# A change to a kernel

A Trainium2 kernel in Tile for eight cores. Each change is traced through the code before it is run; then its result is given, and at the end why.

## The inputs

From the reference program:

~~~python
D_MODEL = 1024
BATCH = 1
SEQ = 1024
DEPTH = 1
CHUNK = 64
Q_BLOCK = 128
EPS = 1e-6
DA_HEADS = 8
DA_HEAD_DIM = 64
DA_WIDTH = DA_HEADS * 2 * DA_HEAD_DIM
ROPE_THETA = 10000.0
ML_HEADS = 4
ML_WIDTH = D_MODEL
ML_HEAD_DIM = ML_WIDTH // ML_HEADS
CONV_WIDTH = 4
D_FF = 2816
FFN_RES = 0.5
N_MOD = 9
kernel_name = "hybrid_diffattn_mlstm_macaron_adaln"
~~~

The reference program's inputs, by name, type and shape, before any split over the cores:

~~~text
x: bfloat16 [1, 1024, 1024]
c: bfloat16 [1, 1024]
w_ada: bfloat16 [1, 1024, 9216]
b_ada: bfloat16 [1, 9216]
g_ff1: bfloat16 [1, 1024]
w1_gate: bfloat16 [1, 1024, 2816]
w1_up: bfloat16 [1, 1024, 2816]
w1_down: bfloat16 [1, 2816, 1024]
g_mix: bfloat16 [1, 1024]
w_in: bfloat16 [1, 1024, 7168]
lambda_q1: bfloat16 [1, 64]
lambda_k1: bfloat16 [1, 64]
lambda_q2: bfloat16 [1, 64]
lambda_k2: bfloat16 [1, 64]
g_subln: bfloat16 [1, 128]
conv_w: bfloat16 [1, 4, 1024]
conv_b: bfloat16 [1, 1024]
w_mq: bfloat16 [1, 4, 256, 256]
w_mk: bfloat16 [1, 4, 256, 256]
w_mv: bfloat16 [1, 4, 256, 256]
w_if: bfloat16 [1, 3, 4, 256, 8]
b_if: bfloat16 [1, 8]
ml_skip: bfloat16 [1, 1024]
g_mlnorm: bfloat16 [1, 1024]
w_proj_a: bfloat16 [1, 1024, 1024]
w_proj_b: bfloat16 [1, 1024, 1024]
w_out: bfloat16 [1, 1024, 1024]
g_ff2: bfloat16 [1, 1024]
w2_gate: bfloat16 [1, 1024, 2816]
w2_up: bfloat16 [1, 1024, 2816]
w2_down: bfloat16 [1, 2816, 1024]
g_final: bfloat16 [1024]
~~~

## The kernel

This version passes the check below.

~~~python
import numpy as np
import ml_dtypes
from concourse import bass, mybir
from concourse.libnrt import PhysicalAddress, get_dma_mask_from_physical, logical_to_physical_core_id
F32, BF, I32 = mybir.dt.float32, mybir.dt.bfloat16, mybir.dt.int32
AF = mybir.ActivationFunctionType
OP = mybir.AluOpType
X = mybir.AxisListType.X
POOL = mybir.EngineType.Pool
GROUPS = [list(range(8))]
EPS = 1e-6
ds = bass.ds
def input_shard_spec():
    pair = ("core_a", "core_b")
    every = ("core_a", "core_b", "hbm")
    return {
        "x": (None, pair, None),
        "w1_gate": (None, None, "hbm"),
        "w1_up": (None, None, "hbm"),
        "w1_down": (None, "hbm", None),
        "w2_gate": (None, None, "hbm"),
        "w2_up": (None, None, "hbm"),
        "w2_down": (None, "hbm", None),
        "w_mq": (None, pair, None, None),
        "w_mk": (None, pair, None, None),
        "w_mv": (None, pair, None, None),
        "w_if": (None, None, pair, None, None),
        "conv_w": (None, None, every),
        "conv_b": (None, every),
        "ml_skip": (None, every),
    }
def _engine_masks(ps, pds):
    free = {pd: get_dma_mask_from_physical(ps, pd) for pd in pds}
    taken, got, per = 0, {}, 16 // len(pds)
    for pd in sorted(pds, key=lambda p: bin(free[p]).count("1")):
        mine = [e for e in range(16) if (free[pd] & ~taken) >> e & 1][:per]
        assert len(mine) == per, (ps, pds)
        got[pd] = sum(1 << e for e in mine)
        taken |= got[pd]
    return [got[pd] for pd in pds]
def _p2p(tc, cc, sem, legs):
    for arm in tc.SwitchCoreId([POOL], n=512):
        rank = arm.logical % 8
        base = arm.logical - rank
        sends = legs(rank)
        if not sends:
            continue
        pds = [logical_to_physical_core_id(base + r, arm.node_id_4, trn_type="TRN2") for r, _, _ in sends]
        if len(set(pds)) == len(pds) and len(pds) > 1:
            masks = _engine_masks(arm.pa.phys, pds)
        else:
            masks = [get_dma_mask_from_physical(arm.pa.phys, pd) for pd in pds]
        transfers = []
        for (r, s, d), pd, m in zip(sends, pds, masks):
            pa = PhysicalAddress.from_phys(pd)
            transfers.append(bass.RemoteDMATransfer(
                dma_engine_mask=m, srcs=[s],
                dsts=[bass.Dst(d, rid=pa.rid, pnc=pa.pnc, write_sem=sem.sem)]))
        cc.remote_dma_fused(transfers)
def _pair(tc, dst, src):
    with tc.collective(replica_groups=GROUPS, shared_outs=[dst], sems=1, alternate_barrier_sems=True) as cc:
        (r,) = cc.sems
        _p2p(tc, cc, r, lambda rk: [(rk ^ 1, src, dst)])
        cc.wait_inc(r, 16, acquire=[dst])
def _bcast(tc, dst, src, **pattern):
    with tc.collective(replica_groups=GROUPS, shared_outs=[dst], sems=1) as cc:
        (r,) = cc.sems
        inc = cc.remote_dma_broadcast_einops(dst, src, remote_sem=r, **pattern)
        cc.wait_inc(r, inc, acquire=[dst])
def _tables():
    inv = 10000.0 ** (-np.arange(0, 64, 2, dtype=np.float32) / 64)
    ang = np.arange(1024, dtype=np.float32)[:, None] * inv[None, :]
    c, s = np.cos(ang).T, np.sin(ang).T
    cos = np.concatenate([c, c, c, c], 0)
    sin = np.concatenate([-s, s, -s, s], 0)
    perm = np.zeros((128, 128), np.float32)
    for m in range(128):
        perm[m ^ 32, m] = 1.0
    maskb = np.zeros((128, 128), np.float32)
    maskb[:64, 64:] = -1e30
    misc = np.concatenate([perm, maskb, cos, sin], 1).astype(ml_dtypes.bfloat16)
    sel = np.zeros((8, 128, 2, 128), np.float32)
    for core in range(8):
        for r in range(8):
            for j in range(2):
                sel[core, r * 8 + 4 * j + core // 2, j, :] = 1.0
    return misc, sel.astype(ml_dtypes.bfloat16), np.eye(128).astype(ml_dtypes.bfloat16)
def kernel(tc, ins, outs):
    nc = tc.nc
    out = outs[0]
    v, s, g, pe, sp = nc.vector, nc.scalar, nc.gpsimd, nc.tensor, nc.sync
    pid = nc.partition_id()
    par = pid % 2
    own_row = par * 128
    oth_row = 128 - par * 128
    with (
        tc.sbuf_pool(name="cst", bufs=1) as cst,
        tc.sbuf_pool(name="wp", bufs=1) as wp,
        tc.sbuf_pool(name="act", bufs=1) as act,
        tc.sbuf_pool(name="rot", bufs=2) as rot,
        tc.psum_pool(name="ps", bufs=1) as psp,
    ):
        def mm(shape, dt=F32, name="mmt"):
            return psp.tile(shape, dt, name=name, tag="mm", bufs=2)
        def flp(shape, dt=F32, name="flt"):
            return psp.tile(shape, dt, name=name, tag="fl", bufs=1)
        def big(shape, dt=F32, name="bigt"):
            return psp.tile(shape, dt, name=name, tag="big", bufs=2)
        epst = cst.tile([128, 1], F32, name="epst")
        v.memset(epst[:], EPS)
        dummy = cst.tile([128, 1], F32, name="dummy")
        def preload(func, after):
            n = after.shape[0]
            s.activation(dummy[0:n, :], after, func, scale=0.0, bias=epst[0:n, :])
        preload(AF.Silu, epst[:])
        cT = cst.tile([128, 8], BF, name="cT")
        sp.dma_start(out=cT[:], in_=ins["c"][0].rearrange("(p k) -> p k", k=8))
        xt = act.tile([128, 2, 1024], BF, name="xt", tag="s1")
        sp.dma_start(out=xt[:, 0, :], in_=ins["x"][0, ds(own_row, 128), :])
        sp.dma_start(out=xt[:, 1, :], in_=ins["x"][0, ds(oth_row, 128), :])
        wa = wp.tile([128, 8, 9, 128], BF, name="wa", tag="wa")
        wav = ins["w_ada"][0].rearrange("(p k) n -> p k n", k=8)
        for k in range(0, 8, 4):
            sp.dma_start(out=wa[:, k:k + 4, 0:2, :].rearrange("p k m n -> p k (m n)"), in_=wav[:, k:k + 4, ds(pid * 256, 256)])
        misc_np, sel_np, id_np = _tables()
        misc_d = nc.inline_tensor(misc_np, name="misc_tab")
        sel_d = nc.inline_tensor(sel_np, name="sel_tab")
        id_d = nc.inline_tensor(id_np, name="id_tab")
        ident = cst.tile([128, 128], BF, name="ident")
        s.dma_start(out=ident[:], in_=id_d[:, :])
        vp = cst.tile([128, 128], BF, name="vp")
        g.memset(vp[:], 0.0)
        s.dma_start(out=vp[0:72, :], in_=ins["b_ada"][0].rearrange("(r n) -> r n", n=128))
        for i, nm in enumerate(("g_ff1", "g_mix", "g_ff2")):
            s.dma_start(out=vp[72 + 8 * i:80 + 8 * i, :], in_=ins[nm][0].rearrange("(r n) -> r n", n=128))
        g.dma_start(out=vp[96:104, :], in_=ins["g_final"].rearrange("(r n) -> r n", n=128))
        g.dma_start(out=vp[104:112, :], in_=ins["g_mlnorm"][0].rearrange("(r n) -> r n", n=128))
        g.dma_start(out=vp[112:113, :], in_=ins["g_subln"][:, :])
        g.dma_start(out=vp[113:117, :], in_=ins["conv_w"][0])
        g.dma_start(out=vp[117:118, :], in_=ins["conv_b"][:, :])
        g.dma_start(out=vp[118:119, :], in_=ins["ml_skip"][:, :])
        cuts = ((0, 256), (256, 640), (640, 1024), (1024, 1408))
        def hold(spots, gate, shape):
            v.tensor_copy(spots, gate.to_broadcast(shape) if len(shape) == 2 else gate.unsqueeze(2).to_broadcast(shape))
        def ffn_weights(pre, queue):
            gv = ins[pre + "_gate"][0].rearrange("(k p) n -> p k n", p=128)
            uv = ins[pre + "_up"][0].rearrange("(k p) n -> p k n", p=128)
            dv = ins[pre + "_down"][0].rearrange("(k p) n -> p k n", p=128)
            gu = []
            for i, (a, b) in enumerate(cuts):
                t = wp.tile([128, 2, 8, b - a], BF, name="%sgu%d" % (pre, i), tag="gu%d" % i)
                gu.append(t)
            def load_gu(i, gate=None):
                a, b = cuts[i]
                if gate is not None:
                    hold(gu[i][0:1, :, 0:8:2, 0], gate, [1, 2, 4])
                for k in range(0, 8, 2):
                    queue.dma_start(out=gu[i][:, 0, k:k + 2], in_=gv[:, k:k + 2, a:b])
                    queue.dma_start(out=gu[i][:, 1, k:k + 2], in_=uv[:, k:k + 2, a:b])
            wd = []
            def load_d():
                wd.append(wp.tile([128, 11, 1024], BF, name=pre + "d", tag="wd"))
                for c in (0, 512):
                    for a in range(11):
                        queue.dma_start(out=wd[0][:, a, c:c + 512], in_=dv[:, a, c:c + 512])
            return gu, wd, load_gu, load_d
        w1 = ffn_weights("w1", sp)
        for i in range(4):
            w1[2](i)
        def load_wa(lo, hi):
            n = (hi - lo) * 128
            for k in range(0, 8, 2):
                sp.dma_start(out=wa[:, k:k + 2, lo:hi, :].rearrange("p k m n -> p k (m n)"), in_=wav[:, k:k + 2, ds(lo * 1024 + pid * n, n)])
        load_wa(2, 5)
        w1[3]()
        load_wa(5, 9)
        wmq = wp.tile([128, 2, 256], BF, name="wmq")
        wmk = wp.tile([128, 2, 256], BF, name="wmk")
        wmv = wp.tile([128, 256], BF, name="wmv")
        wmvo = wp.tile([128, 2, 128], BF, name="wmvo")
        for t, nm in ((wmq, "w_mq"), (wmk, "w_mk")):
            sp.dma_start(out=t[:, 0, :], in_=ins[nm][0, 0, ds(own_row, 128), :])
            sp.dma_start(out=t[:, 1, :], in_=ins[nm][0, 0, ds(oth_row, 128), :])
        sp.dma_start(out=wmv[:], in_=ins["w_mv"][0, 0, ds(own_row, 128), :])
        sp.dma_start(out=wmvo[:, 0, :], in_=ins["w_mv"][0, 0, ds(own_row, 128), ds(own_row, 128)])
        sp.dma_start(out=wmvo[:, 1, :], in_=ins["w_mv"][0, 0, ds(oth_row, 128), ds(own_row, 128)])
        wif = wp.tile([128, 3, 2, 8], BF, name="wif")
        for j in range(3):
            sp.dma_start(out=wif[:, j, :, :], in_=ins["w_if"][0, j, 0].rearrange("(e p) g -> p e g", p=128))
        bif = cst.tile([8, 1], BF, name="bif")
        sp.dma_start(out=bif[:], in_=ins["b_if"][0].rearrange("(g o) -> g o", o=1))
        win = wp.tile([128, 8, 7, 128], BF, name="win", tag="win")
        winv = ins["w_in"][0].rearrange("(k p) n -> p k n", p=128)
        for j in (3, 0, 1, 2):
            for k in range(0, 8, 4):
                sp.dma_start(out=win[:, k:k + 4, j, :], in_=winv[:, k:k + 4, ds(pid * 128 + j * 1024, 128)])
        for k in range(0, 8, 2):
            sp.dma_start(out=win[:, k:k + 2, 4:7, :].rearrange("p k j n -> p k (j n)"), in_=winv[:, k:k + 2, ds(4096 + pid * 384, 384)])
        misc = cst.tile([128, 256], BF, name="misc")
        sp.dma_start(out=misc[:], in_=misc_d[:, 0:256])
        perm, maskb = misc[:, 0:128], misc[:, 128:256]
        sel = cst.tile([128, 2, 128], BF, name="sel")
        sp.dma_start(out=sel[:], in_=sel_d[ds(pid, 1)].rearrange("o p j n -> (o p) j n"))
        lamv = cst.tile([128, 4, 64], BF, name="lamv")
        for i, nm in enumerate(("lambda_q1", "lambda_k1", "lambda_q2", "lambda_k2")):
            sp.dma_start(out=lamv[:, i, :], in_=ins[nm][0].partition_broadcast(128))
        allone = cst.tile([128, 128], BF, name="allone")
        v.memset(allone[:], 1.0)
        onecol = cst.tile([128, 3], BF, name="onecol")
        for i, val in enumerate((1.0 / 1024, 1.0 / 256, 1.0 / 128)):
            v.memset(onecol[:, i:i + 1], val)
        e0 = cst.tile([128, 1], F32, name="e0")
        v.memset(e0[:], 0.0)
        v.memset(e0[0:1, :], 1.0)
        one1 = cst.tile([128, 1], F32, name="one1")
        v.memset(one1[:], 1.0)
        def rsqrt_newton(dst, src, scale=1.0):
            n = src.shape[-1]
            t, h, a = (rot.tile([128, n], F32, name="nw%d" % i, tag="nw%d_%d" % (i, n)) for i in range(3))
            v.tensor_scalar(t[:], src, scale, EPS, OP.mult, OP.add)
            v.tensor_scalar(h[:], src, -0.5 * scale, -0.5 * EPS, OP.mult, OP.add)
            v.tensor_scalar(a[:].bitcast(I32), t[:].bitcast(I32), 1, None, OP.logical_shift_right)
            v.tensor_scalar(dst.bitcast(I32), a[:].bitcast(I32), -1, 0x5F375A86, OP.mult, OP.add)
            for _ in range(2):
                v.tensor_tensor(a[:], dst, dst, OP.mult)
                v.tensor_tensor(a[:], a[:], h[:], OP.mult)
                v.scalar_tensor_tensor(dst, a[:], 1.5, dst, OP.add, OP.mult)
        def rsqrt_col(dst, src, nxt=AF.Silu):
            n = src.shape[0]
            t = rot.tile([n, 1], F32, name="rsc")
            s.activation(t[:], src, AF.Sqrt, bias=epst[0:n, :])
            v.reciprocal(dst, t[:])
            if nxt is not None:
                preload(nxt, t[:])
        def spread(out, col):
            d = rot.tile([128, 128], BF, name="spd")
            v.tensor_scalar(d[:], ident[:], col, None, OP.mult)
            pe.matmul(out, lhsT=allone[:], rhs=d[:], start=True, stop=True)
        sc = cst.tile([128, 8], BF, name="sc")
        s.activation(sc[:], cT[:], AF.Silu)
        ss = act.tile([128, 2], F32, name="ss")
        for t in range(2):
            junk = rot.tile([128, 1024], BF, name="junk", tag="wexp")
            if t == 0:
                s.activation(junk[:], xt[:, t, :], AF.Square, accum_out=ss[:, t:t + 1])
            else:
                v.scalar_tensor_tensor(junk[:], xt[:, t, :], 1.0, xt[:, t, :], OP.mult, OP.mult, accum_out=ss[:, t:t + 1])
        vpT = cst.tile([128, 128], F32, name="vpT")
        pt = mm([128, 128], BF)
        pe.transpose(pt[:], vp[:], ident[:])
        v.tensor_copy(vpT[:], pt[:])
        gff1, gmix, gff2, gfin, gml = (vpT[:, 72 + 8 * i:80 + 8 * i] for i in range(5))
        gsub, cw, cb, skp = vpT[:, 112:113], vpT[:, 113:117], vpT[:, 117:118], vpT[:, 118:119]
        mods = cst.tile([128, 9, 8], F32, name="mods")
        every_of = {lo: cst.tile([128, 8, n], F32, name="me%d" % lo) for lo, n in ((0, 2), (2, 3), (5, 4))}
        def modpart(lo, hi, nm, ps, send):
            n = hi - lo
            pm = ps([128, n])
            for m in range(n):
                for k in range(8):
                    pe.matmul(pm[:, m:m + 1], lhsT=wa[:, k, lo + m, :], rhs=sc[:, k:k + 1], start=k == 0, stop=k == 7)
            mine = cst.tile([128, n], F32, name=nm + "m")
            v.tensor_copy(mine[:], pm[:])
            every = every_of[lo]
            send(every[:], mine[:])
            v.tensor_tensor(mods[:, lo:hi, :].rearrange("p m r -> p (m r)"), every[:].rearrange("p r m -> p (r m)"),
                            vpT[:, lo * 8:hi * 8], OP.add)
        def warm(n, src):
            p = psp.tile([128, 512], F32, name="warm", tag="po", bufs=1)
            for _ in range(n):
                pe.matmul(p[:], lhsT=src[:, 0:128], rhs=src[:, 0:512], start=True, stop=True)
        modpart(0, 2, "ma", mm, lambda d, sr: _bcast(tc, d, sr, repeat="R p f -> S p R f"))
        warm(8, xt[:, 1, :])
        def scale_of(idx, gain, nm):
            t = cst.tile([128, 8], F32, name=nm)
            v.scalar_tensor_tensor(t[:], mods[:, idx, :], 1.0, gain, OP.add, OP.mult)
            return t
        A1 = scale_of(1, gff1, "A1")
        B1 = mods[:, 0, :]
        rs = act.tile([128, 2], F32, name="rs")
        rsqrt_newton(rs[:], ss[:], 1.0 / 1024)
        dr1 = rot.tile([128, 2, 128], BF, name="dr1", tag="dr")
        for i in range(2):
            v.tensor_scalar(dr1[:, i, :], ident[:], rs[:, i:i + 1], None, OP.mult)
        u1 = act.tile([128, 8, 256], BF, name="u1", tag="s3")
        for kk in range(0, 8, 4):
            pt = big([128, 4, 256])
            for k in range(4):
                for i in range(2):
                    pe.matmul(pt[:, k, i * 128:(i + 1) * 128], lhsT=xt[:, i, (kk + k) * 128:(kk + k + 1) * 128], rhs=dr1[:, i, :], start=True, stop=True)
            for k in range(4):
                if k % 2 == 0:
                    v.tensor_scalar(u1[:, kk + k, :], pt[:, k, :], A1[:, kk + k:kk + k + 1], B1[:, kk + k:kk + k + 1], OP.mult, OP.add)
                else:
                    s.activation(u1[:, kk + k, :], pt[:, k, :], AF.Identity, bias=B1[:, kk + k:kk + k + 1], scale=A1[:, kk + k:kk + k + 1])
        xT = act.tile([128, 8, 128], F32, name="xT", tag="s4")
        def gate_up(w, rhs_of, hid, n, lo, mid=None):
            for m in range(11):
                if m == 8 and mid is not None:
                    mid()
                ci = next(i for i, (a, b) in enumerate(cuts) if a <= m * 128 < b)
                o = m * 128 - cuts[ci][0]
                pg, pu = (mm, big)[m % 2]([128, n], name="pg"), (mm, big)[m % 2]([128, n], name="pu")
                for j, p in ((0, pg), (1, pu)):
                    for k in range(8):
                        pe.matmul(p[:], lhsT=w[0][ci][:, j, k, o:o + 128], rhs=rhs_of(k), start=k == 0, stop=k == 7)
                sl = rot.tile([128, n], BF, name="sl")
                s.activation(sl[:], pg[:], AF.Silu)
                v.tensor_tensor(hid[:, m, lo:lo + n], sl[:], pu[:], OP.mult)
        def down(w, hid, lo, done, other=None):
            wd = w[1][0]
            for mh in range(2):
                p = (big, mm)[mh]([128, 4, 64], name="pd")
                for m in range(4):
                    for k in range(11):
                        pe.matmul(p[:, m, :], lhsT=wd[:, k, (mh * 4 + m) * 128:(mh * 4 + m + 1) * 128],
                                  rhs=hid[:, k, lo:lo + 64], start=k == 0, stop=k == 10 and other is None)
                    if other is not None:
                        pe.matmul(p[:, m, :], lhsT=ident[:], rhs=other[:, mh * 4 + m, :], start=False, stop=True)
                done(slice(mh * 4, mh * 4 + 4), p)
        def wide(col):
            return col.unsqueeze(2).to_broadcast([128, col.shape[1], 64])
        def norm_half(h, hf, A, B, u, nxt):
            c = slice(hf * 64, hf * 64 + 64)
            sq = rot.tile([128, 8, 64], BF, name="sq", tag="P0")
            hA = rot.tile([128, 8, 64], BF, name="hA", tag="P1")
            for mh in range(2):
                a = slice(mh * 4, mh * 4 + 4)
                s.activation(sq[:, a, :], h[:, a, c], AF.Square)
            pm = flp([64, 1])
            for k in range(8):
                pe.matmul(pm[:], lhsT=sq[:, k, :], rhs=onecol[:, 0:1], start=k == 0, stop=k == 7)
            v.tensor_tensor(hA[:], h[:, :, c], wide(A), OP.mult)
            rc = rot.tile([64, 1], F32, name="rc")
            rsqrt_col(rc[:], pm[:], nxt)
            d = rot.tile([64, 64], BF, name="spd")
            v.tensor_scalar(d[:], ident[0:64, 0:64], rc[:], None, OP.mult)
            rstd = flp([128, 64])
            pe.matmul(rstd[:], lhsT=allone[0:64, :], rhs=d[:], start=True, stop=True)
            v.tensor_tensor(hA[:], hA[:], rstd[:].unsqueeze(1).to_broadcast([128, 8, 64]), OP.mult)
            v.tensor_tensor(u, hA[:], wide(B), OP.add)
        def residual(snd, rcv, hid, w, gate, resid, send, receive, res, ready):
            def to_send(hf):
                def f(a, p):
                    s.copy(snd[:, hf, a, :], p[:])
                return f
            def keep(hf):
                def f(a, p):
                    c = slice(hf * 64, hf * 64 + 64)
                    v.tensor_tensor(res[:, a, c], p[:], wide(gate[:, a]), OP.mult)
                    v.tensor_tensor(res[:, a, c], res[:, a, c], resid[:, a, c], OP.add)
                return f
            def flow():
                for hf in range(2):
                    down(w, hid, 128 + hf * 64, to_send(hf))
                    send(hf)
                    yield
                receive(0)
                for hf in range(2):
                    if hf == 0:
                        down(w, hid, 0, keep(0), rcv[:, 0])
                        receive(1)
                        yield
                        continue
                    down(w, hid, hf * 64, keep(hf), rcv[:, hf])
                    yield
            return flow()
        hid = act.tile([128, 11, 256], BF, name="hid", tag="hid")
        md = {}
        hg = cst.tile([128, 3, 8], F32, name="hg")
        B2, B3 = mods[:, 3, :], mods[:, 6, :]
        def late_mods(cc, sem):
            def send(d, sr):
                cc.remote_dma_broadcast_einops(d, sr, remote_sem=sem, repeat="R p f -> S p R f")
                cc.wait_inc(sem, 16, acquire=[d])
            modpart(5, 9, "mc", flp, send)
            md["A3"] = scale_of(7, gff2, "A3")
            for i in (1, 2):
                v.tensor_scalar(hg[:, i, :], mods[:, 2 + 3 * i, :], 0.5, None, OP.mult)
        def mixer_mods():
            modpart(2, 5, "mb", flp, lambda d, sr: _bcast(tc, d, sr, repeat="R p f -> S p R f"))
            md["A2"] = scale_of(4, gmix, "A2")
            v.tensor_scalar(hg[:, 0, :], mods[:, 2, :], 0.5, None, OP.mult)
        gate_up(w1, lambda k: u1[:, k, :], hid, 256, 0, mid=mixer_mods)
        preload(AF.Sqrt, hid[:, 10, 255:256])
        for kk in range(0, 8, 4):
            pt = flp([128, 4, 128], BF)
            for k in range(4):
                pe.transpose(pt[:, k, :], xt[:, 0, (kk + k) * 128:(kk + k + 1) * 128], ident[:])
            s.copy(xT[:, kk:kk + 4, :], pt[:])
        dg = cst.tile([128, 4, 128], BF, name="dg")
        for j in range(4):
            v.tensor_scalar(dg[:, j, :], ident[:], cw[:, j:j + 1], None, OP.mult)
        b8 = cst.tile([8, 1], F32, name="b8")
        v.tensor_scalar(b8[:], bif[:], 0.125, None, OP.mult)
        gsubs = cst.tile([128, 1], F32, name="gsubs")
        v.tensor_scalar(gsubs[:], gsub, 1.0 - 0.2, None, OP.mult)
        skh = cst.tile([128, 1], F32, name="skh")
        v.tensor_scalar(skh[:], skp, 0.5, None, OP.mult)
        gmh = cst.tile([128, 8], F32, name="gmh")
        v.tensor_scalar(gmh[:], gml, 0.5, None, OP.mult)
        gw = cst.tile([128, 2, 8], BF, name="gw")
        def gate_weights():
            wT = rot.tile([128, 3, 2, 128], BF, name="wT", tag="a", bufs=1)
            pt = flp([128, 6, 128], BF)
            for j, wt in enumerate((wmq[:, 0, :], wmk[:, 0, :], wmv[:])):
                for e in range(2):
                    pe.transpose(pt[:, 2 * j + e, :], wt[:, e * 128:(e + 1) * 128], ident[:])
            v.tensor_copy(wT[:].rearrange("p a b c -> p (a b) c"), pt[:])
            pgw = flp([128, 2, 8])
            for o, js in ((0, (0, 1)), (1, (2,))):
                for n, (j, e) in enumerate([(j, e) for j in js for e in range(2)]):
                    pe.matmul(pgw[:, o, :], lhsT=wT[:, j, e, :], rhs=wif[:, j, e, :], start=n == 0, stop=n == 2 * len(js) - 1)
            v.tensor_copy(gw[:], pgw[:])
        def pair_sends(cc, sem, dst, src):
            _p2p(tc, cc, sem, lambda rk: [(rk ^ 1, src, dst)])
        snd1 = act.tile([128, 2, 8, 64], BF, name="snd1", tag="snd")
        rcv1 = act.tile([128, 2, 8, 64], BF, name="rcv1", tag="rcv")
        h1 = act.tile([128, 8, 128], F32, name="h1", tag="s5")
        u2 = act.tile([128, 2, 8, 64], BF, name="u2", tag="u")
        uall = act.tile([128, 2, 8, 8, 64], BF, name="uall", tag="uall")
        with tc.collective(replica_groups=GROUPS, shared_outs=[rcv1[:], uall[:], every_of[5][:]], sems=5, alternate_barrier_sems=True) as cc:
            sm = cc.sems
            fl = residual(snd1, rcv1, hid, w1, hg[:, 0, :], xT,
                          lambda hf: pair_sends(cc, sm[hf], rcv1[:, hf], snd1[:, hf]),
                          lambda hf: cc.wait_inc(sm[hf], 16, acquire=[rcv1[:, hf]]), h1, None)
            next(fl)
            next(fl)
            A2 = md["A2"]
            gate_weights()
            for hf in range(2):
                next(fl)
                norm_half(h1, hf, A2, B2, u2[:, hf], AF.Silu if hf else None)
                cc.remote_dma_broadcast_einops(uall[:, hf], u2[:, hf], remote_sem=sm[2 + hf], repeat="R p k t -> S p R k t")
            warm(16, u2[:, 0].rearrange("p k t -> p (k t)"))
            for hf in range(2):
                cc.wait_inc(sm[2 + hf], 16, acquire=[uall[:, hf]])
            late_mods(cc, sm[4])
            A3 = md["A3"]
        def halves(tok):
            return tok.rearrange("p (r h t) -> p h r t", r=8, h=2)
        def proj(j, hf, p):
            for k in range(8):
                pe.matmul(p[:].rearrange("p (a b) -> p a b", a=8), lhsT=win[:, k, j, :],
                          rhs=uall[:, hf, :, k, :], start=k == 0, stop=k == 7)
        def by_rank(p):
            return p[:].rearrange("p (a b) -> p a b", a=8)
        pk = act.tile([128, 16 + 2048], BF, name="pk", tag="pk")
        v.memset(pk[:, 0:16], 0.0)
        prt = act.tile([128, 2048], BF, name="prt", tag="s1")
        xm, xc = pk[:, 16:1040], pk[:, 1040:2064]
        mix = act.tile([128, 2816], BF, name="mix", tag="hid")
        kz = mix[:, 0:2048].rearrange("p (a b) -> p a b", a=2)
        vt = act.tile([128, 8, 130], BF, name="vt")
        v.memset(vt[:, :, 128:130], 1.0)
        sc3 = wp.tile([128, 6144], BF, name="sc3", tag="gu3")
        qz = sc3[:, 0:2048].rearrange("p (a b) -> p a b", a=2)
        cosT, sinT = sc3[:, 2048:3072], sc3[:, 3072:4096]
        Mt = sc3[:, 4096:6144].bitcast(F32)
        scf = wp.tile([128, 3, 1024], F32, name="scf", tag="gu2")
        lf, Ft, at = scf[:, 0, :], scf[:, 1, :], scf[:, 2, :]
        scr = wp.tile([128, 11264], BF, name="scr", tag="wd")
        early = scr[:, 0:3072].rearrange("p (a b c) -> p a b c", a=8, b=3)
        skx = scr[:, 3072:4096].rearrange("p (a b) -> p a b", a=8)
        va = scr[:, 4096:5136].rearrange("p (a b) -> p a b", a=8)
        hT = scr[:, 9856:10880].rearrange("p (a b) -> p a b", a=8)
        ear = act.tile([128, 24, 128], BF, name="ear")
        skr = act.tile([128, 8, 128], BF, name="skr", tag="skr")
        sp.dma_start(out=sc3[:, 2048:4096], in_=misc_d[:, 256:2304])
        v.memset(qz[64:128, 0, :], 0.0)
        v.memset(qz[0:64, 1, :], 0.0)
        v.memset(kz[64:128, 0, :], 1.0)
        v.memset(kz[0:64, 1, :], 1.0)
        v.memset(va[:, :, 128:130], 1.0)
        def proj_xm(hf):
            p = mm([128, 512])
            proj(3, hf, p)
            v.tensor_copy(halves(xm)[:, hf], by_rank(p))
        def dense_weight(nm, tag, gate=None):
            t = wp.tile([128, 8, 1024], BF, name=nm + "_s", tag=tag)
            if gate is not None:
                hold(t[0:1, :, 0:1024:512], gate, [1, 8, 2])
            vw = ins[nm][0].rearrange("(k p) n -> p k n", p=128)
            for c in (0, 512):
                for k in range(8):
                    sp.dma_start(out=t[:, k, c:c + 512], in_=vw[:, k, c:c + 512])
            return t
        def conv(n):
            p = mm([128, 512])
            for j in range(4):
                pe.matmul(p[:], lhsT=dg[:, j, :], rhs=pk[:, 13 + j + n * 512:13 + j + n * 512 + 512], start=j == 0, stop=j == 3)
            s.activation(xc[:, n * 512:(n + 1) * 512], p[:], AF.Silu, bias=cb)
        def qk(j, hf):
            sca = (0.125, 1.0)[j]
            raw = rot.tile([128, 512], BF, name="raw", tag="P0")
            t1 = rot.tile([128, 512], BF, name="t1", tag="P1")
            t2 = rot.tile([128, 512], BF, name="t2", tag="aT")
            p = mm([128, 512])
            proj(j, hf, p)
            s.activation(raw[:], p[:], AF.Copy, scale=sca)
            p2 = mm([128, 512])
            pe.matmul(p2[:], lhsT=perm, rhs=raw[:], start=True, stop=True)
            v.tensor_tensor(by_rank(t1), by_rank(raw), halves(cosT)[:, hf], OP.mult)
            v.tensor_tensor(by_rank(t2), by_rank(p2), halves(sinT)[:, hf], OP.mult)
            z2 = (qz, kz)[j]
            v.tensor_tensor(halves(z2[0:64, 0, :])[:, hf], by_rank(t1[0:64]), by_rank(t2[0:64]), OP.add)
            v.tensor_tensor(halves(z2[64:128, 1, :])[:, hf], by_rank(t1[64:128]), by_rank(t2[64:128]), OP.add)
        ghl = act.tile([8, 2, 1024], BF, name="ghl", tag="s2")
        def gates(n):
            c = slice(n * 512, n * 512 + 512)
            p = mm([8, 512])
            pe.matmul(p[:], lhsT=gw[:, 0, :], rhs=xc[:, c], start=True, stop=False)
            pe.matmul(p[:], lhsT=gw[:, 1, :], rhs=xm[:, c], start=False, stop=True)
            v.tensor_scalar(ghl[:, 0, c], p[:], b8[:], None, OP.add)
            v.scalar_tensor_tensor(ghl[:, 1, c], p[:], b8[:], ghl[:, 0, c], OP.add, OP.subtract)
        def filler(j, hf):
            p = flp([128, 512])
            proj(j, hf, p)
            s.activation(early[:, :, j - 4, hf * 64:hf * 64 + 64], by_rank(p), AF.Tanh, scale=0.5)
        vT = scr[:, 5248:6272]
        def values(hf):
            p = flp([128, 512])
            proj(2, hf, p)
            s.copy(halves(vT)[:, hf], by_rank(p))
        def values_flip(n):
            p = flp([128, 4, 128], BF)
            for i in range(4):
                pe.transpose(p[:, i, :], vT[:, (n * 4 + i) * 128:(n * 4 + i + 1) * 128], ident[:])
            s.copy(vt[:, n * 4:n * 4 + 4, 0:128], p[:])
        proj_xm(0)
        qk(0, 0)
        proj_xm(1)
        conv(0)
        conv(1)
        gates(0)
        gates(1)
        qk(1, 0)
        values(0)
        gall = act.tile([128, 2, 1024], BF, name="gall", tag="s3")
        v.memset(gall[64:128, :, :], 0.0)
        with tc.collective(replica_groups=GROUPS, shared_outs=[gall[0:64], prt[:]], sems=2) as cc:
            sm = cc.sems
            cc.remote_dma_broadcast_einops(gall[0:64], ghl[:], remote_sem=sm[0], repeat="R p h f -> S (R p) h f")
            pair_sends(cc, sm[1], prt[:], pk[:, 16:2064])
            cc.wait_inc(sm[0], 16, acquire=[gall[0:64]])
            cc.wait_inc(sm[1], 16, acquire=[prt[:]])
        def forget_gates():
            for n in range(2):
                c = slice(n * 512, n * 512 + 512)
                pf = psp.tile([128, 512], F32, name="pf", tag="po", bufs=1)
                for hl in range(2):
                    pe.matmul(pf[:], lhsT=sel[:, 1, :], rhs=gall[:, hl, c], start=hl == 0, stop=hl == 1)
                s.activation(lf[:, c], pf[:], AF.Softplus, scale=-1.0)
            preload(AF.Exp, lf[:, 1023:1024])
            v.tensor_tensor_scan(Ft[:], one1[:].to_broadcast([128, 1024]), lf[:], 0.0, OP.mult, OP.subtract)
        forget_gates()
        lam = cst.tile([128, 1], F32, name="lam")
        lpr = rot.tile([128, 2, 64], F32, name="lpr", tag="a", bufs=1)
        lsm = cst.tile([128, 2], F32, name="lsm")
        for i in range(2):
            v.tensor_tensor(lpr[:, i, :], lamv[:, 2 * i, :], lamv[:, 2 * i + 1, :], OP.mult)
        v.tensor_reduce(lsm[:], lpr[:], X, OP.add)
        lz = cst.tile([128, 1], F32, name="lz")
        v.tensor_scalar(lz[:], lf[:, 1023:1024], 0.0, None, OP.mult)
        s.activation(lsm[:], lsm[:], AF.Exp, bias=lz[:])
        v.tensor_tensor(lam[:], lsm[:, 1:2], lsm[:, 0:1], OP.subtract)
        v.tensor_scalar(lam[:], lam[:], -0.2, None, OP.add)
        w2 = ffn_weights("w2", sp)
        here = gall[0:1, 1, 1023:1024]
        w2[2](0, gate=here)
        w2[2](1, gate=here)
        wpb = dense_weight("w_proj_b", "wa", gate=here)
        qk(0, 1)
        qk(1, 1)
        xmk = (xm, prt[:, 0:1024])
        xck = (xc, prt[:, 1024:2048])
        mq = act.tile([128, 2, 1024], BF, name="mq", tag="s3")
        mk = act.tile([128, 2, 1024], BF, name="mk", tag="s2")
        def mproj(wt, dst, sca, e, n):
            p = mm([128, 512])
            for k in range(2):
                pe.matmul(p[:], lhsT=wt[:, k, e * 128:(e + 1) * 128], rhs=xck[k][:, n * 512:(n + 1) * 512], start=k == 0, stop=k == 1)
            s.activation(dst[:, e, n * 512:(n + 1) * 512], p[:], AF.Copy, scale=sca)
        ya = act.tile([128, 8, 128], BF, name="ya", tag="snd")
        hr = act.tile([128, 8, 128], BF, name="hr", tag="rcv")
        yar = act.tile([128, 8, 128], BF, name="yar", tag="yar")
        nmb = act.tile([128, 2, 8], BF, name="nmb")
        oraw = act.tile([128, 8, 128], F32, name="oraw", tag="s4")
        osq = act.tile([128, 8], F32, name="osq")
        PT = {}
        lfb = lf.bitcast(BF)
        def maxes(i):
            w = (i + 1) * 128
            for c in range(2):
                sct = big([128, 1024], name="sct")
                for lo in range(0, w, 512):
                    hi = min(w, lo + 512)
                    last = hi == w
                    pe.matmul(sct[:, lo:hi], lhsT=qz[:, c, i * 128:(i + 1) * 128], rhs=kz[:, c, lo:hi], start=True, stop=not last)
                    if last:
                        pe.matmul(sct[:, w - 128:w], lhsT=ident[:], rhs=maskb, start=False, stop=True)
                v.tensor_reduce(nmb[:, c, i:i + 1], sct[:, 0:w], X, OP.max, negate=True)
        def max_rows(n):
            for c in range(2):
                p = mm([128, 512], name="mr")
                for t in range(4):
                    pe.matmul(p[:, t * 128:(t + 1) * 128], lhsT=nmb[:, c, n * 4 + t:n * 4 + t + 1].to_broadcast([128, 128]), rhs=ident[:], start=True, stop=True)
                r = 64 - 64 * c
                s.copy(qz[r:r + 1, c, n * 512:n * 512 + 512], p[r:r + 1, :])
        def probs(n, j):
            lo = max(j, 4 * n)
            w = (4 * n + 4 - lo) * 128
            p = big([128, 2, 512], name="st")
            for c in range(2):
                pe.matmul(p[:, c, 0:w], lhsT=kz[:, c, j * 128:(j + 1) * 128], rhs=qz[:, c, lo * 128:(4 * n + 4) * 128], start=True, stop=j < 4 * n)
                if j >= 4 * n:
                    pe.matmul(p[:, c, 0:128], lhsT=maskb, rhs=ident[:], start=False, stop=True)
            room = {2: (mix, 2048), 3: (mix, 2560)} if n == 0 else {0: (sc3, 2048), 1: (sc3, 3072), 2: (lfb, 0), 3: (lfb, 1024), 6: (mix, 2048), 7: (mix, 2560)}
            if j in room:
                t, o = room[j]
                t = t[:, o:o + 2 * w].rearrange("p (a b) -> p a b", a=2)
            else:
                t = act.tile([128, 2, w], BF, name="PT%d_%d" % (n, j), tag="PT%d" % (j % 4))
            s.activation(t[:, :, :], p[:, :, 0:w], AF.Exp)
            PT[n, j] = t, lo
        def weigh(i):
            n = i // 4
            p = psp.tile([128, 2, 130], F32, name="po", tag="po", bufs=1)
            for c in range(2):
                for j in range(i + 1):
                    t, lo = PT[n, j]
                    pe.matmul(p[:, c, 0:129], lhsT=t[:, c, (i - lo) * 128:(i - lo + 1) * 128], rhs=vt[:, j, 0:129], start=j == 0, stop=j == i)
            r = rot.tile([128, 2], F32, name="r")
            v.reciprocal(r[:], p[:, :, 128])
            v.tensor_tensor(r[:, 1:2], r[:, 1:2], lam[:], OP.mult)
            t0 = rot.tile([128, 128], F32, name="t0", tag="P0")
            s.activation(t0[:], p[:, 0, 0:128], AF.Copy, scale=r[:, 0:1])
            v.scalar_tensor_tensor(oraw[:, i, :], p[:, 1, 0:128], r[:, 1:2], t0[:], OP.mult, OP.add)
            jk = rot.tile([128, 128], BF, name="jk", tag="P1")
            s.activation(jk[:], oraw[:, i, :], AF.Square, accum_out=osq[:, i:i + 1])
        def attended(n):
            a = slice(n * 4, n * 4 + 4)
            ro = rot.tile([128, 4], F32, name="ro")
            rsqrt_newton(ro[:], osq[:, a], 1.0 / 128)
            yn = rot.tile([128, 4, 128], BF, name="yn", tag="aT")
            v.tensor_tensor(yn[:], oraw[:, a, :], ro[:].unsqueeze(2).to_broadcast([128, 4, 128]), OP.mult)
            pT = mm([128, 4, 128], BF, name="pTy")
            for t in range(4):
                pe.transpose(pT[:, t, :], yn[:, t, :], ident[:])
            v.tensor_scalar(ya[:, a, :], pT[:], gsubs[:], None, OP.mult)
        G = {}
        goff = 5248
        for j in range(8):
            G[j] = scr[:, goff:goff + 1024 - j * 128]
            goff += 1024 - j * 128
        acol = act.tile([128, 8], F32, name="acol")
        emrow = at[0:1, 0:512].bitcast(BF)
        def cell_key(j):
            n = 1024 - j * 128
            w = rot.tile([128, 1024], BF, name="wexp")
            s.activation(w[:, 0:n], Mt[:, j * 128:1024], AF.Exp, bias=acol[:, j:j + 1], scale=-1.0)
            g.affine_select(out=w[:, 0:128], in_=w[:, 0:128], pattern=[[1, 128]], compare_op=OP.is_ge, fill=0.0, base=0, channel_multiplier=-1)
            for lo in range(0, n, 512):
                hi = min(n, lo + 512)
                p = mm([128, 512], name="pS")
                for e in range(2):
                    pe.matmul(p[:, 0:hi - lo], lhsT=mk[:, e, j * 128:(j + 1) * 128], rhs=mq[:, e, j * 128 + lo:j * 128 + hi], start=e == 0, stop=e == 1)
                v.tensor_tensor(G[j][:, lo:hi], p[:, 0:hi - lo], w[:, lo:hi], OP.mult)
        def cell_out(i):
            p = mm([128, 130])
            for j in range(i + 1):
                pe.matmul(p[:, 0:129], lhsT=G[j][:, (i - j) * 128:(i - j + 1) * 128], rhs=va[:, j, 0:129], start=j == 0, stop=j == i)
            pe.matmul(p[:, 129:130], lhsT=emrow[0:1, i * 128:(i + 1) * 128], rhs=allone[0:1, 0:1], start=True, stop=True)
            dn = rot.tile([128, 1], F32, name="dn")
            em = rot.tile([128, 1], F32, name="em")
            v.tensor_copy(em[:], p[:, 129:130])
            v.tensor_scalar(dn[:], p[:, 128:129], -1.0, em[:], OP.mult, OP.max)
            v.tensor_tensor(dn[:], p[:, 128:129], dn[:], OP.max)
            v.reciprocal(dn[:], dn[:])
            ht = rot.tile([128, 128], BF, name="ht", bufs=4)
            s.activation(ht[:], p[:, 0:128], AF.Copy, scale=dn[:])
            return ht
        def cell_flip(n, hts):
            pT = mm([128, 4, 128], BF, name="pTh")
            for t in range(4):
                pe.transpose(pT[:, t, :], hts[t][:], ident[:])
            s.copy(hT[:, n * 4:n * 4 + 4, :], pT[:])
        def input_gates():
            for n in range(2):
                c = slice(n * 512, n * 512 + 512)
                pi = mm([128, 512])
                for hl in range(2):
                    pe.matmul(pi[:], lhsT=sel[:, 0, :], rhs=gall[:, hl, c], start=hl == 0, stop=hl == 1)
                v.tensor_tensor(at[:, c], pi[:], Ft[:, c], OP.subtract)
            v.tensor_tensor_scan(Mt[:], at[:], at[:], 0.0, OP.max, OP.max)
            pc = mm([128, 8])
            for i in range(8):
                pe.matmul(pc[:, i:i + 1], lhsT=at[:, i * 128:(i + 1) * 128], rhs=e0[:], start=True, stop=True)
            v.tensor_copy(acol[:], pc[:])
        def floors():
            g.tensor_tensor(out=lf[0:1, :], in0=Ft[0:1, :], in1=Mt[0:1, :], op=OP.add)
            s.activation(emrow[:], lf[0:1, :], AF.Exp, scale=-1.0)
        values(1)
        values_flip(0)
        values_flip(1)
        for i in range(4):
            maxes(i)
        max_rows(0)
        for i in range(4, 8):
            maxes(i)
        input_gates()
        floors()
        for wt, dst, sca in ((wmq, mq, 1.0), (wmk, mk, 1.0 / 16)):
            for n in range(2):
                for e in range(2):
                    mproj(wt, dst, sca, e, n)
        for n in range(2):
            p = mm([128, 4, 128])
            for t in range(4):
                i = n * 4 + t
                for k in range(2):
                    pe.matmul(p[:, t, :], lhsT=xmk[k][:, i * 128:(i + 1) * 128], rhs=wmvo[:, k, :], start=k == 0, stop=k == 1)
            s.copy(va[:, n * 4:n * 4 + 4, 0:128], p[:])
        max_rows(1)
        for j in range(4):
            probs(0, j)
        for i in range(4):
            weigh(i)
        for j in range(8):
            probs(1, j)
            cell_key(j)
            if j == 0:
                v.tensor_scalar(skx[:], xc.rearrange("p (a b) -> p a b", a=8), skh[:], None, OP.mult)
            if j == 3:
                attended(0)
                hts = [cell_out(i) for i in range(4)]
                cell_flip(0, hts)
        for i in range(4, 8):
            weigh(i)
        attended(1)
        for hf in range(2):
            for j in (4, 5, 6):
                filler(j, hf)
        wpa, wout = dense_weight("w_proj_a", "win"), dense_weight("w_out", "uall", gate=here)
        hts = [cell_out(i) for i in range(4, 8)]
        def th(g3, c, a=slice(0, 8)):
            return ear[:, g3 * 8 + a.start:g3 * 8 + a.stop, c]
        mAg = act.tile([128, 2, 8, 128], BF, name="mAg", tag="s1")
        mB, mg = mAg[:, 0], mAg[:, 1]
        def dense(w, rhs, hf, done):
            c = slice(hf * 64, hf * 64 + 64)
            for mh in range(2):
                p = (mm, big)[mh]([128, 4, 64], name="pdn")
                for m in range(4):
                    for k in range(8):
                        pe.matmul(p[:, m, :], lhsT=w[:, k, (mh * 4 + m) * 128:(mh * 4 + m + 1) * 128], rhs=rhs[:, k, c], start=k == 0, stop=k == 7)
                done(mh, c, p)
        def doneB(mh, c, p):
            a = slice(mh * 4, mh * 4 + 4)
            v.scalar_tensor_tensor(mB[:, a, c], th(2, c, a), 1.0, p[:], OP.add, OP.mult)
        def doneA(mh, c, p):
            a = slice(mh * 4, mh * 4 + 4)
            v.scalar_tensor_tensor(mg[:, a, c], th(1, c, a), 1.0, p[:], OP.add, OP.mult)
            v.tensor_tensor(mg[:, a, c], mg[:, a, c], mB[:, a, c], OP.add)
        MANUAL = {mybir.EngineType.PE, mybir.EngineType.Activation, mybir.EngineType.DVE}
        def col_rms(sq, pm, n, per, div):
            for i in range(n):
                for k in range(per):
                    pe.matmul(pm[:, i:i + 1], lhsT=sq[:, per * i + k, :], rhs=onecol[:, div:div + 1], start=k == 0, stop=k == per - 1)
            rt, r = rot.tile([128, n], F32, name="rt"), rot.tile([128, n], F32, name="rr")
            s.activation(rt[:], pm[:], AF.Sqrt, bias=epst[:])
            v.reciprocal(r[:], rt[:])
            return r
        def tail_a():
            with tc.manual_schedule(engines=MANUAL):
                sqh = rot.tile([128, 8, 128], BF, name="sqh", tag="wexp")
                s.activation(sqh[:], hr[:], AF.Square)
                v.tensor_tensor(z[:], hr[:], gmh[:].unsqueeze(2).to_broadcast([128, 8, 128]), OP.mult)
                rh = col_rms(sqh, flp([128, 4]), 4, 2, 1)
                rsh = mm([128, 4, 128])
                for hd in range(4):
                    spread(rsh[:, hd, :], rh[:, hd:hd + 1])
                def half(hf):
                    c = slice(hf * 64, hf * 64 + 64)
                    zk = z[:, :, c].rearrange("p (h k) t -> p h k t", k=2)
                    for k in range(2):
                        v.tensor_tensor(zk[:, :, k, :], zk[:, :, k, :], rsh[:, :, c], OP.mult)
                    v.tensor_tensor(z[:, :, c], z[:, :, c], skr[:, :, c], OP.add)
                    v.scalar_tensor_tensor(yb[:, :, c], th(0, c), 1.0, z[:, :, c], OP.add, OP.mult)
                half(0)
                half(1)
                for hf in range(2):
                    dense(wpb, yb, hf, doneB)
        with tc.collective(replica_groups=GROUPS, shared_outs=[ear[:], skr[:], hr[:], yar[:]], sems=4) as cc:
            sm = cc.sems
            cc.remote_dma_broadcast_einops(skr[:], skx[:], remote_sem=sm[0], rearrange="R P S f -> S P R f")
            cc.remote_dma_broadcast_einops(yar[:], ya[:], remote_sem=sm[3], rearrange="R P S f -> S P R f")
            cell_flip(1, hts)
            preload(AF.Sqrt, hT[:, 7, 127:128])
            cc.remote_dma_broadcast_einops(ear[:].rearrange("p (r a) f -> p r a f", a=3), early[:], remote_sem=sm[1], rearrange="R P S a f -> S P R a f")
            cc.remote_dma_broadcast_einops(hr[:], hT[:], remote_sem=sm[2], rearrange="R P S f -> S P R f")
            cc.wait_inc(sm[0], 16, acquire=[skr[:]])
            cc.wait_inc(sm[3], 16, acquire=[yar[:]])
            cc.wait_inc(sm[1], 16, acquire=[ear[:]])
            cc.wait_inc(sm[2], 16, acquire=[hr[:]])
            zyb = act.tile([128, 2, 8, 128], BF, name="zyb", tag="pk")
            z, yb = zyb[:, 0], zyb[:, 1]
            tail_a()
        w2[2](2)
        w2[3]()
        w2[2](3)
        h2 = act.tile([128, 8, 128], F32, name="h2", tag="s4")
        def doneO(mh, c, p):
            a = slice(mh * 4, mh * 4 + 4)
            v.tensor_tensor(h2[:, a, c], p[:], wide(hg[:, 1, a]), OP.mult)
            v.tensor_tensor(h2[:, a, c], h2[:, a, c], h1[:, a, c], OP.add)
        for hf in range(2):
            dense(wpa, yar, hf, doneA)
        u3 = act.tile([128, 2, 8, 64], BF, name="u3", tag="u")
        u3p = act.tile([128, 2, 8, 64], BF, name="u3p", tag="skr")
        hid2 = act.tile([128, 11, 256], BF, name="hid2", tag="hid")
        with tc.collective(replica_groups=GROUPS, shared_outs=[u3p[:]], sems=2, alternate_barrier_sems=True) as cc:
            sm = cc.sems
            for hf in range(2):
                dense(wout, mg, hf, doneO)
                norm_half(h2, hf, A3, B3, u3[:, hf], AF.Silu if hf else None)
                pair_sends(cc, sm[hf], u3p[:, hf], u3[:, hf])
            for hf in range(2):
                cc.wait_inc(sm[hf], 16, acquire=[u3p[:, hf]])
        gate_up(w2, lambda k: u3[:, 0, k, :], hid2, 64, 0)
        gate_up(w2, lambda k: u3[:, 1, k, :], hid2, 64, 64)
        gate_up(w2, lambda k: u3p[:, :, k, :], hid2, 128, 128)
        preload(AF.Sqrt, hid2[:, 10, 255:256])
        snd2 = act.tile([128, 2, 8, 64], BF, name="snd2", tag="snd")
        rcv2 = act.tile([128, 2, 8, 64], BF, name="rcv2", tag="rcv")
        h3 = act.tile([128, 8, 128], F32, name="h3", tag="s1")
        of = act.tile([64, 2, 1024], BF, name="of", tag="s2")
        fin = [act.tile([64, 8, 1024], BF, name="fin0", tag="uall"), wp.tile([64, 8, 1024], BF, name="fin1", tag="win")]
        outv = out[0].rearrange("(r h t) d -> h t r d", r=8, h=2)
        with tc.collective(replica_groups=GROUPS, shared_outs=[rcv2[:], fin[0][:], fin[1][:]], sems=4, alternate_barrier_sems=True) as cc:
            sm = cc.sems
            fl = residual(snd2, rcv2, hid2, w2, hg[:, 2, :], h2,
                          lambda hf: pair_sends(cc, sm[hf], rcv2[:, hf], snd2[:, hf]),
                          lambda hf: cc.wait_inc(sm[hf], 16, acquire=[rcv2[:, hf]]), h3, None)
            next(fl)
            next(fl)
            for hf in range(2):
                next(fl)
                c = slice(hf * 64, hf * 64 + 64)
                sq = rot.tile([128, 8, 64], BF, name="sq", tag="P0")
                hgf = rot.tile([128, 8, 64], BF, name="hgf", tag="P1")
                for mh in range(2):
                    a = slice(mh * 4, mh * 4 + 4)
                    s.activation(sq[:, a, :], h3[:, a, c], AF.Square)
                v.tensor_tensor(hgf[:], h3[:, :, c], wide(gfin), OP.mult)
                pm = mm([64, 1])
                for k in range(8):
                    pe.matmul(pm[:], lhsT=sq[:, k, :], rhs=onecol[:, 0:1], start=k == 0, stop=k == 7)
                rf = rot.tile([64, 1], F32, name="rf")
                rsqrt_col(rf[:], pm[:], None)
                for mh in range(2):
                    pT = mm([64, 512], BF, name="pTf")
                    for k in range(4):
                        pe.transpose(pT[:, k * 128:(k + 1) * 128], hgf[:, mh * 4 + k, :], ident[:])
                    if mh == 0:
                        v.tensor_scalar(of[:, hf, 0:512], pT[:], rf[:], None, OP.mult)
                    else:
                        s.activation(of[:, hf, 512:1024], pT[:], AF.Copy, scale=rf[:])
                cc.remote_dma_broadcast_einops(fin[hf][:], of[:, hf], remote_sem=sm[2 + hf], repeat="R p f -> S p R f")
            for hf in range(2):
                cc.wait_inc(sm[2 + hf], 16, acquire=[fin[hf][:]])
                for r in range(0, 8, 2):
                    (sp if r % 4 else s).dma_start(out=outv[hf, :, r:r + 2, :], in_=fin[hf][:, r:r + 2, :])
~~~

## The check

Each version is built for the chip and then run in the instruction-level simulator with its race detector on. The run must end, and the outputs must be finite and agree with the reference within bounds. A version can fail by a data race, a semaphore race, a deadlock, NaN or inf, wrong values, a read of memory that it has not written, or a refusal by the build. The simulator fills memory that was never written with NaN and refuses most reads of bytes that still belong to an earlier tile. Tile gives a tile its slot at its first write; tiles of one tag take their slots in the order in which the code first writes them, while other ready work may be reordered; a deadlock over slots is found when the kernel is built.

## Change 1, to the kernel above

~~~diff
--- before.py
+++ after.py
@@ -625,7 +625,7 @@
             PT[n, j] = t, lo
         def weigh(i):
             n = i // 4
-            p = psp.tile([128, 2, 130], F32, name="po", tag="po", bufs=1)
+            p = big([128, 2, 130], name="po") if i in (5, 7) else psp.tile([128, 2, 130], F32, name="po", tag="po", bufs=1)
             for c in range(2):
                 for j in range(i + 1):
                     t, lo = PT[n, j]
@@ -634,7 +634,7 @@
             v.reciprocal(r[:], p[:, :, 128])
             v.tensor_tensor(r[:, 1:2], r[:, 1:2], lam[:], OP.mult)
             t0 = rot.tile([128, 128], F32, name="t0", tag="P0")
-            s.activation(t0[:], p[:, 0, 0:128], AF.Copy, scale=r[:, 0:1])
+            v.tensor_scalar(t0[:], p[:, 0, 0:128], r[:, 0:1], None, OP.mult)
             v.scalar_tensor_tensor(oraw[:, i, :], p[:, 1, 0:128], r[:, 1:2], t0[:], OP.mult, OP.add)
             jk = rot.tile([128, 128], BF, name="jk", tag="P1")
             s.activation(jk[:], oraw[:, i, :], AF.Square, accum_out=osq[:, i:i + 1])
@@ -644,7 +644,7 @@
             rsqrt_newton(ro[:], osq[:, a], 1.0 / 128)
             yn = rot.tile([128, 4, 128], BF, name="yn", tag="aT")
             v.tensor_tensor(yn[:], oraw[:, a, :], ro[:].unsqueeze(2).to_broadcast([128, 4, 128]), OP.mult)
-            pT = mm([128, 4, 128], BF, name="pTy")
+            pT = psp.tile([128, 4, 128], BF, name="pTy", tag="po", bufs=1)
             for t in range(4):
                 pe.transpose(pT[:, t, :], yn[:, t, :], ident[:])
             v.tensor_scalar(ya[:, a, :], pT[:], gsubs[:], None, OP.mult)
@@ -678,7 +678,7 @@
             v.tensor_tensor(dn[:], p[:, 128:129], dn[:], OP.max)
             v.reciprocal(dn[:], dn[:])
             ht = rot.tile([128, 128], BF, name="ht", bufs=4)
-            s.activation(ht[:], p[:, 0:128], AF.Copy, scale=dn[:])
+            v.tensor_scalar(ht[:], p[:, 0:128], dn[:], None, OP.mult)
             return ht
         def cell_flip(n, hts):
             pT = mm([128, 4, 128], BF, name="pTh")
@@ -703,13 +703,6 @@
         values(1)
         values_flip(0)
         values_flip(1)
-        for i in range(4):
-            maxes(i)
-        max_rows(0)
-        for i in range(4, 8):
-            maxes(i)
-        input_gates()
-        floors()
         for wt, dst, sca in ((wmq, mq, 1.0), (wmk, mk, 1.0 / 16)):
             for n in range(2):
                 for e in range(2):
@@ -721,6 +714,13 @@
                 for k in range(2):
                     pe.matmul(p[:, t, :], lhsT=xmk[k][:, i * 128:(i + 1) * 128], rhs=wmvo[:, k, :], start=k == 0, stop=k == 1)
             s.copy(va[:, n * 4:n * 4 + 4, 0:128], p[:])
+        for i in range(4):
+            maxes(i)
+        max_rows(0)
+        for i in range(4, 8):
+            maxes(i)
+        input_gates()
+        floors()
         max_rows(1)
         for j in range(4):
             probs(0, j)
@@ -735,6 +735,7 @@
                 attended(0)
                 hts = [cell_out(i) for i in range(4)]
                 cell_flip(0, hts)
+        hts = [cell_out(i) for i in range(4, 8)]
         for i in range(4, 8):
             weigh(i)
         attended(1)
@@ -742,7 +743,6 @@
             for j in (4, 5, 6):
                 filler(j, hf)
         wpa, wout = dense_weight("w_proj_a", "win"), dense_weight("w_out", "uall", gate=here)
-        hts = [cell_out(i) for i in range(4, 8)]
         def th(g3, c, a=slice(0, 8)):
             return ear[:, g3 * 8 + a.start:g3 * 8 + a.stop, c]
         mAg = act.tile([128, 2, 8, 128], BF, name="mAg", tag="s1")
~~~

### Trace

1. Hunks in order.
 - `weigh`: accumulator `p` goes to tag `big` for i = 5 and 7, and stays on `po` otherwise.
 - `weigh`: `t0` is now written by VectorE `tensor_scalar` instead of ScalarE.
 - `attended`: `pT` moves from tag `mm` to `po` (bufs=1).
 - `cell_out`: `ht` is written by VectorE.
 - `maxes`, `max_rows(0)`, `input_gates`, `floors` move below the `mproj` loops and the `va` loop. This touches tags `mm`, `big`, act tags `s3`/`s2`, and `gall`, `mq`, `mk`, `at`, `Mt`, `acol`, `lf`.
 - The second `hts` moves above `weigh(4..7)`, touching tags `ht` and `mm`.

2. PSUM size. `[128, 2, 130]` F32 is 1040 bytes, inside one 2 KiB bank at the start of a 4 KiB `big` slot. `pTy` is 4*128*2 = 1024 bytes, inside the `po` bank. Banks are mm 2, fl 1, big 4, po 1: eight, unchanged.

3. Does sharing a bank spoil the two groups c = 0 and c = 1? The c = 1 `start=True` clears written bits over the bank, but group c = 0 has finished all its matmuls by then and its data stays, because the Trainium skill's PSUM page says only bits are cleared. Closed.

4. New VectorE operands. `v.tensor_scalar(t0[:], p[:, 0, 0:128], r[:, 0:1], None, OP.mult)` has one PSUM tensor and an F32 [128,1] scalar in SBUF, with `r` written by `v.reciprocal(r[:], p[:, :, 128])`. `ht` likewise uses `dn` after its reciprocal. Both outputs are in SBUF, so the narrow-write rule for PSUM does not apply.

5. `po` order: weigh 0, 1, 2, 3, `pTy` of `attended(0)`, weigh 4, weigh 6, `pTy` of `attended(1)`. Each earlier tile is read by instructions that do not need a later `po` tile: `attended(1)` needs `oraw[:, 4:8]`, made from weigh 4 to 7. For `big`, weigh 5 and 7 come after `probs(1, 7)`, whose tile is freed by its Exp. No cycle there.

6. Moved second `hts`. It reads `G[0..7]`, all written by `cell_key(7)`, plus `va` and `emrow`. Tag `ht` has 4 slots; the first four are read by `cell_flip(0, hts)` in trip j = 3. The new four stay live until `cell_flip(1, hts)`. Nothing between them needs an `ht` slot. Closed.

7. The moved max and gate block: which tiles does `mproj` first write? `mq = act.tile([128, 2, 1024], BF, name="mq", tag="s3")` in pool `act`, bufs=1. The earlier owner of that slot is `gall = act.tile([128, 2, 1024], BF, name="gall", tag="s3")`. Who still reads `gall`? `forget_gates` and the three early `hold` gates come before. `input_gates` reads it with `pe.matmul(pi[:], lhsT=sel[:, 0, :], rhs=gall[:, hl, c], ...)`, and this is now after `mproj` in the code. A slot is handed over only after every accessor of the old tile, so the first write of `mq` waits for these matmuls.

8. Can the scheduler simply run `input_gates` first? Its `pi = mm([128, 512])` is of tag `mm`, bufs=2, and tiles of one tag are first written in code order. Order on `mm` now: four `mproj` tiles for `mq`, four for `mk`, two `va` tiles, one or more `max_rows(0)` tiles, then `pi`.
 Trip 1 (n=0, e=0): matmuls fill slot A; `s.activation(dst[:, e, ...], p[:], AF.Copy, ...)` must write `mq` and is blocked on `s3`.
 Trip 2 (n=0, e=1): fills slot B; its copy is blocked too.
 Trip 3 (n=1, e=0): needs A or B, and neither is released, since only the blocked copies read them.
 `pi`, many tiles later in the same tag, is never written. So `gall` is never released.

9. Is the late `gate=here` of `w_out` a similar cycle that already existed? `hold` there writes `wp` tag `uall`, which has no earlier tile in pool `wp` (the other `uall` tiles are in `act`), and reads only `gall`. It is ready at once and can move ahead of `mq`. It does not free the slot by itself, as the `pi` matmuls remain.

10. The old order closed this: `input_gates` took its `mm` tiles before any `mproj` tile. `mk` on `s2` waits only for `ghl`, read by the collective, so it adds nothing.

11. Weighing. Steps 2 to 6 leave no fault. Steps 7 and 8 give a cycle that holds on every schedule: `mq` waits for `gall`, `gall` for `pi`, `pi` for an `mm` slot, and the `mm` slots for copies into `mq`. The forecast is a slot deadlock found when the kernel is built.

Verdict before the run: it deadlocks (chance of passing: 3 in 100).

### Result

The version deadlocked.

~~~text
concourse.bass_interp.DeadlockException: Deadlock detected!
Tile w2gu3_2856 (needed by I-3903, InstDMACopy from kernel.py::158) is waiting for a slot of tag 'gu3' of pool 'wp' (bufs=1); all of that tag's slots are held by sc3_2210.
Tile w2d_3880 (needed by I-3881, InstDMACopy from kernel.py::165) is waiting for a slot of tag 'wd' of pool 'wp' (bufs=1); all of that tag's slots are held by scr_2212.
Tile w2gu2_2855 (needed by I-3872, InstDMACopy from kernel.py::158) is waiting for a slot of tag 'gu2' of pool 'wp' (bufs=1); all of that tag's slots are held by scf_2211.
Tile mq_2931 (needed by I-2965, InstActivation from kernel.py::583) is waiting for a slot of tag 's3' of pool 'act' (bufs=1); all of that tag's slots are held by gall_2312.
Tile mmt_2970 (needed by I-2971, InstMatmult from kernel.py::582) is waiting for a slot of tag 'mm' of pool 'ps' (bufs=2); all of that tag's slots are held by mmt_2962, mmt_2966.
If the tiles on a line above must be live at the same time, raise bufs= for their tag or give some of them another tag.
Core 0, ins I-2972, InstMatmult from kernel.py::582 deadlocked waiting for instruction I-2971, InstMatmult from kernel.py::582 to start in instruction I-2972
Core 0, ins I-2973, InstActivation from kernel.py::583 deadlocked waiting for instruction I-2972, InstMatmult from kernel.py::582 to complete in instruction I-2973
Core 0, ins I-2975, InstMatmult from kernel.py::582 deadlocked waiting for instruction I-2971, InstMatmult from kernel.py::582 to start in instruction I-2975
Core 0, ins I-2977, InstActivation from kernel.py::583 deadlocked waiting for instruction I-2976, InstMatmult from kernel.py::582 to complete in instruction I-2977
Core 0, ins I-2980, InstMatmult from kernel.py::582 deadlocked waiting for instruction I-2979, InstMatmult from /
~~~

## Trying a fix

Step 8 found this fault: mq_2931, needed by the copy I-2965, waits for gall_2312 on s3, and mmt_2970 waits for mmt_2962 and mmt_2966. A repair must place the mm tiles of input_gates before those of mproj; the other moves can stay.

~~~diff
--- before.py
+++ after.py
@@ -704,4 +704,5 @@
         values_flip(0)
         values_flip(1)
+        input_gates()
         for wt, dst, sca in ((wmq, mq, 1.0), (wmk, mk, 1.0 / 16)):
             for n in range(2):
@@ -720,5 +721,4 @@
         for i in range(4, 8):
             maxes(i)
-        input_gates()
         floors()
         max_rows(1)
~~~

The two pi tiles and pc now precede every mproj tile on mm, and their inputs are ready, so gall can be released and the copies into mq can run. The late w_out gate needs no later mm tile. floors stays below, touching neither gall nor mm, and still precedes the reuse of lf by probs. The remaining risk is a second cycle on po, big or ht that the first deadlock hid; their orders show none. Chance of passing: 88 in 100.

The patched version passed the check.

The run confirms that the patched version builds and passes the check; it was not run on a chip. The patch cures the fault by putting only `input_gates()` back before `mproj`, now ahead of `maxes` as well, and gives up that part of the move; `maxes`, `max_rows(0)` and `floors` stay below. The try's "must" is too strict: another place to mend would be the tag of `pi` and `pc`, for instance `po`, though no run tested that.

## Why change 1 failed

Tiles of one tag are first written in code order, as the check states, and a slot passes on only after the last reader of its old tile. In the kernel before the change, `input_gates` took its `mm` slots ahead of `mproj`, so the last matmuls that read `gall` never waited for a slot held by a copy into `mq`.

On a chip. The build stops while the instructions are being ordered, so no program exists and nothing reaches a chip.

On a chip. The build stops while the instructions are being ordered, so no program exists and nothing reaches a chip.

The trace in hindsight. Steps 7 and 8 decided the case and hold: step 7 gives the late reader of `gall`, and step 8 the `mm` slots that it could not get. Step 10 named what protected the passing kernel, and the patched version restores that order. By the loop `for c in range(2)`, `max_rows(0)` takes two `mm` tiles, so the first `pi` is the thirteenth `mm` tile counted from the first of `mproj`. The edits weighed in steps 2 to 6 remain in the patched version, which passed, and that fits those closings in the simulator.

To carry over. When a block that reads an old tile is moved below the code that first writes the tile that is to take over its slot, check whether the block also needs slots of a tag that the successor's producers already hold. Count that tag's tiles in code order up to the block's first one: where the block's reads of the old tile themselves need a slot of that tag, the block is stuck if those that cannot be released before the successor is written fill all of the tag's slots.
